# A change to a kernel

A Trainium2 kernel in Tile. Each change is traced through the code before it is run; then its result is given, and at the end why.

## The inputs

From the reference program:

~~~python
D_MODEL = 1024
BATCH = 1
SEQ = 512
DEPTH = 2
HEAD_DIM = 64
EPS = 1e-6
N_BRANCH = 3
CONV_WIDTH = D_MODEL
CONV_KERNEL = 31
RET_HEADS = 4
RET_QK_DIM = D_MODEL // RET_HEADS
RET_V_DIM = 2 * RET_QK_DIM
RET_CHUNK = 128
RET_THETA = 10000.0
ATTN_HEADS = D_MODEL // HEAD_DIM
ATTN_KV_HEADS = 4
ATTN_WINDOW = 128
ATTN_BLOCK = 128
ROPE_THETA = 500000.0
ROPE_DIM = HEAD_DIM // 4
IN_SPLITS = (
    2 * CONV_WIDTH,
    CONV_WIDTH,
    RET_HEADS * RET_QK_DIM,
    RET_HEADS * RET_QK_DIM,
    RET_HEADS * RET_V_DIM,
    RET_HEADS * RET_V_DIM,
    ATTN_HEADS * HEAD_DIM,
    ATTN_KV_HEADS * HEAD_DIM,
    ATTN_KV_HEADS * HEAD_DIM,
    ATTN_HEADS * HEAD_DIM,
    N_BRANCH * D_MODEL,
)
IN_WIDTH = sum(IN_SPLITS)
kernel_name = 'hybrid_conv_retention_swa_encoder'
_drawn_inputs = setup_inputs
def setup_inputs(seed: int = 0) -> dict:
    key = jax.random.key(seed)
    ks = jax.random.split(key, 18)
    nrm = jax.random.normal
    f32 = jnp.float32
    ret_base = jnp.log(-jnp.log1p(-(2.0 ** (-5.0 - jnp.arange(RET_HEADS, dtype=f32)))))
    return {
        'x': nrm(ks[0], (BATCH, SEQ, D_MODEL), f32),
        'norm_g': 1.0 + 0.02 * nrm(ks[1], (DEPTH, D_MODEL), f32),
        'w_in': nrm(ks[2], (DEPTH, D_MODEL, IN_WIDTH), f32) * D_MODEL ** -0.5,
        'b_gate': 0.1 * nrm(ks[3], (DEPTH, N_BRANCH * D_MODEL), f32),
        'conv_dw': nrm(ks[4], (DEPTH, CONV_KERNEL, CONV_WIDTH), f32) * CONV_KERNEL ** -0.5,
        'conv_b': 0.02 * nrm(ks[5], (DEPTH, CONV_WIDTH), f32),
        'conv_ln_g': 1.0 + 0.02 * nrm(ks[6], (DEPTH, CONV_WIDTH), f32),
        'conv_ln_b': 0.02 * nrm(ks[7], (DEPTH, CONV_WIDTH), f32),
        'ret_decay': ret_base + 0.05 * nrm(ks[8], (DEPTH, 2, RET_HEADS), f32),
        'q_norm_g': 1.0 + 0.02 * nrm(ks[9], (DEPTH, HEAD_DIM), f32),
        'k_norm_g': 1.0 + 0.02 * nrm(ks[10], (DEPTH, HEAD_DIM), f32),
        'attn_sink': 0.5 * nrm(ks[11], (DEPTH, ATTN_HEADS), f32),
        'w_conv_out': nrm(ks[12], (DEPTH, CONV_WIDTH, D_MODEL), f32) * CONV_WIDTH ** -0.5,
        'w_ret_out': nrm(ks[13], (DEPTH, RET_HEADS * RET_V_DIM, D_MODEL), f32) * (RET_HEADS * RET_V_DIM) ** -0.5,
        'w_attn_out': nrm(ks[14], (DEPTH, ATTN_HEADS * HEAD_DIM, D_MODEL), f32) * (ATTN_HEADS * HEAD_DIM) ** -0.5,
        'w_out': nrm(ks[15], (DEPTH, D_MODEL, D_MODEL), f32) * D_MODEL ** -0.5,
    }
def setup_inputs(seed=0):
    import zlib
    import numpy as np
    out = dict(_drawn_inputs(seed))
    spreads = {}
    factors = {'b_gate': 2.757,
     'conv_b': 5.323,
     'conv_ln_g': 8.0,
     'conv_ln_b': 8.0,
     'q_norm_g': 8.0,
     'k_norm_g': 8.0,
     'attn_sink': 8.0}
    for name, (base, spread) in spreads.items():
        noise = np.random.default_rng([zlib.crc32(name.encode()), seed]).standard_normal(out[name].shape)
        drawn = base * np.exp(spread * noise) if base else spread * noise
        out[name] = __import__('jax').numpy.asarray(drawn.astype(out[name].dtype))
    for name, factor in factors.items():
        out[name] = (out[name] * factor).astype(out[name].dtype)
    return out
~~~

## The kernel

This version passes the check below. Parts that the changes do not touch are left out, as marked.

~~~python
# ... lines 1 to 5 stand in the diff
import concourse.tile as tile
from concourse import mybir
from concourse.bass_utils import run_bass_kernel_spmd as _run
F32 = mybir.dt.float32
F32R = mybir.dt.float32r
AF = mybir.ActivationFunctionType
ALU = mybir.AluOpType
AX = mybir.AxisListType
PSUM = bass.MemoryType.PSUM
DEPTH, S, D, P = 2, 512, 1024, 128
NK = D // P
EPS = 1e-6
TAPS = 31
# ... lines 19 to 30 stand in the diff
    def __init__(self, a, b):
        self.t = (a, b)
    def __getitem__(self, k):
        return self.t[k // 4][:, k % 4, :]
class Builder:
    def __init__(self, tc, ctx, io):
        self.tc, self.nc, self.io = tc, tc.nc, io
        self.keys = []
        pool = lambda name, bufs, **kw: ctx.enter_context(tc.tile_pool(name=name, bufs=bufs, **kw))
        self.const = pool("const", 1)
# ... lines 41 to 45 left out
        self.whp = pool("whp", 3)
        self.wlp = pool("wlp", 3)
        self.small = pool("small", 2)
        self.psum = pool("psum", 8, space=PSUM)
        self.dram = pool("dram", 1, space=bass.MemoryType.DRAM)
# ... lines 51 to 59 stand in the diff
        return Pair(self.t8(name + "a", dt), self.t8(name + "b", dt))
    def t2(self, name, dt=F32):
        return self.mid.tile([P, S], dt, name=name, tag="t2")
    def ps(self, name):
        return self.psum.tile([P, S], F32, name=name, tag="ps")
    def load_w(self, i):
        if i < DEPTH * NSUB and i not in self.raw:
            t = self.rawp.tile([P, 1024], F32, name="wraw", tag="wraw")
            self.nc.sync.dma_start(out=t, in_=self.io["wpk"][i])
            self.raw[i] = t
    def split_w(self, i):
        if i < DEPTH * NSUB and i not in self.split:
            self.load_w(i)
            r = self.raw[i]
            wh = self.whp.tile([P, 1024], F32R, name="wh", tag="wh")
            wl = self.wlp.tile([P, 1024], F32R, name="wl", tag="wl")
            self.nc.scalar.copy(out=wh, in_=r)
            self.nc.vector.tensor_tensor(out=wl, in0=r, in1=wh.bitcast(F32), op=ALU.subtract)
            self.split[i] = (wh, wl)
    def weights(self, key):
        i = self.pos
        self.pos += 1
        self.keys.append(key)
        for j in range(i, i + 3):
            self.split_w(j)
        for j in range(i + 3, i + 6):
            self.load_w(j)
        return self.split.pop(i)
    def later(self, fn=None):
# ... lines 89 to 104 stand in the diff
        (ah, al), (bh, bl) = a, b
        self.mm(out, ah, bh, start, False)
        self.mm(out, ah, bl, False, False)
        self.mm(out, al, bh, False, stop)
    def coltile(self, col, evac):
        wh, wl = self.weights(("ct", self.l, col))
# ... lines 111 to 117 stand in the diff
        p = self.ps("pot")
        for k in range(NK):
            c = slice(k * P, (k + 1) * P)
            self.mm3(p, (wh[:, c], wl[:, c]), (src[0][k], src[1][k]), k == 0, k == NK - 1)
        self.later(lambda: evac(p))
    def tokens(self, kind, col, width, kper, evac):
        pt = [self.ps(f"ptk{t}") for t in range(4)]
        for kp in range(NK // kper):
            wh, wl = self.weights((kind, self.l, col, kp))
            for kk in range(kper):
                k = kp * kper + kk
# ... lines 129 to 135 stand in the diff
        if scale is None:
            nc.scalar.copy(out=hi, in_=src)
            nc.vector.tensor_tensor(out=lo, in0=src, in1=hi.bitcast(F32), op=ALU.subtract)
        else:
            nc.scalar.activation(out=hi, in_=src, func=AF.Copy, scale=scale)
            nc.vector.scalar_tensor_tensor(out=lo, in0=src, scalar=scale, in1=hi.bitcast(F32), op0=ALU.mult, op1=ALU.subtract)
    def token_sums(self, acc):
        p = self.ps("pss")
        for t in range(4):
            self.mm(p[:, t:t + 1], acc[:, t * P:(t + 1) * P], self.ones[:, 0:1], True, True)
        return p
    def token_rstd(self, p):
# ... lines 148 to 154 stand in the diff
            nc.vector.tensor_scalar(out=dg[:, t * P:(t + 1) * P], in0=self.ident, scalar1=r[:, t:t + 1], scalar2=None, op0=ALU.mult)
        return dg
    def spread(self, dg):
        p = self.ps("pbc")
        self.mm(p, self.ones, dg, True, True)
        return p
    def setup(self):
        nc, io = self.nc, self.io
        self.x = self.pair("x0")
        for k in range(NK):
            q = (nc.sync, nc.gpsimd)[k % 2]
            q.dma_start(out=self.x[k], in_=io["xT"][k])
        self.ones = self.const.tile([P, P], F32, name="ones")
# ... lines 168 to 174 stand in the diff
        self.ident = cst[:, K_ID:K_ID + P]
        self.mask = cst[:, K_MASK:K_MASK + 3 * P]
# ... lines 177 to 212 stand in the diff
        nc.scalar.activation(out=self.lg, in_=prm[:, O_RD:O_RD + 8], func=AF.Exp)
        nc.vector.tensor_scalar(out=self.lg[:, 0:4], in0=self.lg[:, 0:4], scalar1=-1.0, scalar2=None, op0=ALU.mult)
# ... lines 215 to 237 stand in the diff
        self.hilo(hi[:, base + 1, :], lo[:, base + 1, :], c)
    def toeplitz(self, h):
        nc = self.nc
        E = self.wide.tile([P, NTOE], F32, name="E", tag="wide")
        B = self.wide.tile([P, NTOE], F32, name="En", tag="wide")
        nc.sync.dma_start(out=E, in_=self.io["toe"][0])
        nc.sync.dma_start(out=B, in_=self.io["toe"][1])
        nc.scalar.activation(out=B, in_=B, func=AF.Copy, scale=self.lg[:, 4 + h:5 + h])
        nc.vector.scalar_tensor_tensor(out=E, in0=E, scalar=self.lg[:, h:h + 1], in1=B, op0=ALU.mult, op1=ALU.add)
        nc.scalar.activation(out=E, in_=E, func=AF.Exp)
        return E
    def conv_in(self, c):
        nc, prm = self.nc, self.prm
        hold = {}
        self.coltile(C_B + c * P, lambda p: hold.update(b=p))
        def evac(p):
# ... lines 254 to 261 stand in the diff
            w = prm[:, O_DW + c * TAPS + k:O_DW + c * TAPS + k + 1]
            if k == 0:
                nc.vector.tensor_scalar(out=self.y[c], in0=src, scalar1=w, scalar2=prm[:, O_CB + c:O_CB + c + 1], op0=ALU.mult, op1=ALU.add)
# ... lines 265 to 287 stand in the diff
            for kt in range(2):
                js = slice(j * P, (j + 1) * P)
                self.mm3(p, (qkh[:, 2 + kt, js], qkl[:, 2 + kt, js]), (qkh[:, kt, :], qkl[:, kt, :]), kt == 0, kt == 1)
            def sevac(p=p, j=j):
                pf = self.t2("pf")
                nc.vector.scalar_tensor_tensor(out=pf, in0=p, scalar=1.0 / 16.0, in1=E[:, 384 - j * P:896 - j * P], op0=ALU.mult, op1=ALU.mult)
                Ph.append(self.t2("Ph", F32R))
                Pl.append(self.t2("Pl", F32R))
                self.hilo(Ph[j], Pl[j], pf)
            old, self.pending = self.pending, sevac
            if old:
                old()
        gate = self.t8("gate")
        def gevac(p, kt):
            th = self.t2("th")
            nc.scalar.activation(out=th, in_=p, func=AF.Tanh, scale=0.5)
            nc.vector.scalar_tensor_tensor(out=gate[:, kt, :], in0=th, scalar=1.0, in1=p, op0=ALU.add, op1=ALU.mult)
# ... lines 305 to 307 left out
        mv = self.small.tile([P, 4, 2], F32, name="mv", tag="mv")
        on = self.t8("on")
        for t in range(4):
            for j in range(4):
                ts_ = slice(t * P, (t + 1) * P)
                self.mm3(pv[t], (Ph[j][:, ts_], Pl[j][:, ts_]), (vh[:, j, :], vl[:, j, :]), j == 0, j == 3)
            def pevac(t=t):
                st = self.small.tile([P, 6], F32, name="st", tag="st")
                nc.vector.bn_stats(out=st, in_=pv[t])
                nc.vector.bn_aggr(out=mv[:, t, :], in_=st)
            self.later(pevac)
        def norm():
            v = self.small.tile([P, 4], F32, name="gn_v", tag="gn_v")
            r = self.small.tile([P, 4], F32, name="gn_r", tag="gn_r")
            b = self.small.tile([P, 4], F32, name="gn_b", tag="gn_b")
            nc.vector.tensor_scalar(out=v, in0=mv[:, :, 1], scalar1=EPS, scalar2=None, op0=ALU.add)
            nc.gpsimd.tensor_tensor(out=r, in0=v, in1=self.mhalf[:, 0:4], op=ALU.pow)
# ... lines 325 to 337 stand in the diff
                nc.tensor.transpose(p[:, t * P:(t + 1) * P], on[:, t, kt * P:(kt + 1) * P], self.ident)
# ... lines 339 to 344 stand in the diff
                m = 2 * mp + mm
                p = self.ps("pro")
                for kt in range(4):
                    c = slice((mm * 4 + kt) * P, (mm * 4 + kt + 1) * P)
                    self.mm3(p, (wh[:, c], wl[:, c]), (ogh[:, kt, :], ogl[:, kt, :]), kt == 0, kt == 3)
                def oevac(p=p, m=m):
                    if h == 0:
                        nc.scalar.copy(out=self.merged[m], in_=p)
# ... lines 353 to 401 stand in the diff
            z = self.t2("z")
            th = self.t2("th")
            nc.vector.tensor_tensor(out=z, in0=y[k], in1=rb, op=ALU.mult)
            nc.vector.tensor_scalar(out=z, in0=z, scalar1=prm[:, O_LG + k:O_LG + k + 1], scalar2=prm[:, O_LB + k:O_LB + k + 1], op0=ALU.mult, op1=ALU.add)
            nc.scalar.activation(out=th, in_=z, func=AF.Tanh, scale=0.5)
            nc.vector.tensor_tensor(out=z, in0=z, in1=cg[k], op=ALU.mult)
# ... lines 408 to 416 stand in the diff
            c = O_BG + m
            nc.scalar.activation(out=th0[m], in_=p, func=AF.Tanh, scale=0.5, bias=prm[:, c:c + 1])
        def oevac(p, m):
            nc.vector.scalar_tensor_tensor(out=th0[m], in0=th0[m], scalar=1.0, in1=p, op0=ALU.add, op1=ALU.mult)
            nc.gpsimd.tensor_tensor(out=self.merged[m], in0=self.merged[m], in1=th0.pop(m), op=ALU.add)
# ... lines 422 to 427 stand in the diff
        for t in range(4):
            nc.scalar.copy(out=qn[:, 4 * t:4 * t + 4, :], in_=pt[t][:, :256].rearrange("p (h d) -> p h d", h=4))
        sq = scratch.rearrange("p a b -> p (a b)")[:, 0:1024]
        nc.scalar.activation(out=sq, in_=qn.rearrange("p a b -> p (a b)"), func=AF.Square)
        v = self.small.tile([P, 16], F32, name="qk_v", tag="qk_v")
        r = self.small.tile([P, 16], F32, name="qk_r", tag="qk_r")
        nc.vector.tensor_reduce(out=v, in_=sq.rearrange("p (a b) -> p a b", b=64), axis=AX.X, op=ALU.add)
        nc.vector.tensor_scalar(out=v, in0=v, scalar1=1.0 / 64, scalar2=EPS, op0=ALU.mult, op1=ALU.add)
        nc.gpsimd.tensor_tensor(out=r, in0=v, in1=self.mhalf, op=ALU.pow)
        nc.vector.tensor_tensor(out=qn, in0=qn, in1=r.unsqueeze(2).to_broadcast([P, 16, 64]), op=ALU.mult)
        nc.vector.tensor_tensor(out=qn, in0=qn, in1=gain.unsqueeze(1).to_broadcast([P, 16, 64]), op=ALU.mult)
        q4 = qn.rearrange("p (t h) d -> p t h d", t=4)
        uw = self.t2("rot")
# ... lines 441 to 443 left out
        nc.vector.tensor_tensor(out=u, in0=q4[:, :, :, 0:16], in1=rc, op=ALU.mult)
        for o in (0, 8):
            rs = self.rs[:, :, o:o + 8].unsqueeze(2).to_broadcast([P, 4, 4, 8])
            nc.vector.tensor_tensor(out=w[:, :, :, o:o + 8], in0=q4[:, :, :, 8 - o:16 - o], in1=rs, op=ALU.mult)
        nc.vector.tensor_tensor(out=q4[:, :, :, 0:16], in0=u, in1=w, op=ALU.add)
        return qn
    def transposes(self, stage, dst, eng):
        nc = self.nc
        st = stage.rearrange("p a b -> p (a b)").rearrange("p (a b) -> p a b", b=P)
        for t in range(4):
            p = self.ps("ptq")
            for h in range(4):
                nc.tensor.transpose(p[:, h * P:(h + 1) * P], st[:, 4 * t + h, :], self.ident)
            d = dst[:, :, t * P:(t + 1) * P]
            s = p.rearrange("p (h q) -> p h q", h=4)
            if eng == "act":
# ... lines 460 to 466 stand in the diff
        st = {}
        def kvevac(pt):
            for t in range(4):
                v = pt[t][:, 256:512].rearrange("p (g d) -> p g d", g=4)
                nc.scalar.copy(out=V[:, t, :, 0:64], in_=v)
                nc.vector.tensor_tensor(out=V[:, t, :, 64:128], in0=v, in1=V[:, t, :, 0:64].bitcast(F32), op=ALU.subtract)
            sh = self.t8("sh")
            sl = self.t8("sl")
            kn = self.qk_norm(pt, prm[:, O_KG:O_KG + 64], sh)
            dup = kn.unsqueeze(2).to_broadcast([P, 16, 2, 64])
            v4 = lambda s: s.rearrange("p a b -> p (a b)").rearrange("p (a c b) -> p a c b", c=2, b=64)
            nc.scalar.copy(out=v4(sh).bitcast(F32R), in_=dup)
            nc.vector.tensor_tensor(out=v4(sl).bitcast(F32R), in0=dup, in1=v4(sh), op=ALU.subtract)
            st["k"] = (sh, sl)
        def qevac(pt):
            sq = self.t8("stq")
            qn = self.qk_norm(pt, prm[:, O_QG:O_QG + 64], sq)
            s3 = sq.rearrange("p a b -> p (a b)").rearrange("p (a b) -> p a b", b=P)
# ... lines 485 to 521 stand in the diff
            moff = (b0 - (n - 1)) * P
            sc = self.wide.tile([P, 4, 385], F32, name="sc", tag="wide")
            m = self.small.tile([P, 4], F32, name="sm_m", tag="sm_m")
            nm = self.small.tile([P, 4], F32, name="sm_n", tag="sm_n")
            den = self.small.tile([P, 4], F32, name="sm_d", tag="sm_d")
            nc.gpsimd.tensor_copy(out=sc[:, :, w:w + 1], in_=prm[:, O_SINK + 4 * g:O_SINK + 4 * g + 4].unsqueeze(2))
            ps = []
            for h in range(4):
                p = self.ps("psa")
                lhs = qT[:, h, n * P:(n + 1) * P]
                self.mm(p[:, :w], lhs, kTh[:, g, b0 * P:b1 * P], True, False)
                self.mm(p[:, :w], lhs, kTl[:, g, b0 * P:b1 * P], False, True)
                ps.append(p)
            def soft():
                for h in range(4):
                    sk = prm[:, O_SINK + 4 * g + h:O_SINK + 4 * g + h + 1]
# ... lines 538 to 546 left out
        def C(i):
# ... lines 548 to 554 left out
            for p in pp:
                hi = self.t2("pth", F32R)
                lo = self.t2("ptl", F32R)
                self.hilo(hi, lo, p)
                pts.append((hi, lo))
        def Dv(i):
            g, n = steps[i]
            sc, b0, b1, pts = info.pop(i)
            p = self.ps("pao")
            nb = b1 - b0
            for b in range(nb):
                for q in range(2):
                    self.mm(p, V[:, b0 + b, g, :], pts[b][q], b == 0 and q == 0, b == nb - 1 and q == 1)
            def evac():
                tmp = self.t2("tmp")
                nc.scalar.copy(out=tmp[0:64, :], in_=p[64:128, :])
                pv_ = p.rearrange("p (c e q) -> p c e q", c=2, e=2)
                tv = tmp.rearrange("p (c e q) -> p c e q", c=2, e=2)
                half = og.t[g // 2][:, 2 * (g % 2):2 * (g % 2) + 2, n * P:(n + 1) * P]
                for e in range(2):
                    nc.vector.tensor_tensor(out=half[64 * e:64 * e + 64], in0=pv_[0:64, :, e, :], in1=tv[0:64, :, e, :], op=ALU.add)
                if n == 3:
# ... lines 577 to 604 stand in the diff
        og = self.og
        ogh = self.pair("ogh2", F32R)
        ogl = self.pair("ogl2", F32R)
        for k in range(8):
            self.hilo(ogh[k], ogl[k], og[k], 0.5)
        mh = self.pair("mh", F32R)
        ml = self.pair("ml", F32R)
        def oevac(p, m):
            t = self.t2("mt")
            nc.vector.scalar_tensor_tensor(out=t, in0=self.g2[m], scalar=1.0, in1=p, op0=ALU.add, op1=ALU.mult)
            nc.vector.tensor_tensor(out=t, in0=t, in1=self.merged[m], op=ALU.add)
            self.hilo(mh[m], ml[m], t, 0.5)
        for m in range(8):
            self.outtile("oa", m, (ogh, ogl), lambda p, m=m: oevac(p, m))
        self.flush()
        last = l == DEPTH - 1
        src = self.io["xT"] if l == 0 else self.xd[l - 1]
        xs = {}
        def load_x(m):
            if m < 8:
                xs[m] = self.t2("xr")
                nc.sync.dma_start(out=xs[m], in_=src[m])
        load_x(0)
# ... lines 628 to 639 stand in the diff
        self.flush()
def pack_weights(keys, w_in, w_co, w_ro, w_ao, w_o):
    out = np.empty((len(keys), P, 1024), np.float32)
    outs = {"oc": w_co, "oa": w_ao, "ow": w_o}
    for i, key in enumerate(keys):
        kind, l = key[0], key[1]
        if kind == "ct":
            b = w_in[l][:, key[2]:key[2] + P].reshape(8, P, P).transpose(1, 0, 2)
        elif kind == "xs":
            _, _, col, kp = key
            b = w_in[l][kp * 256:(kp + 1) * 256, col:col + 512].reshape(2, P, 512).transpose(1, 0, 2)
        elif kind == "q":
            _, _, col, kp = key
            b = w_in[l][kp * 512:(kp + 1) * 512, col:col + 256].reshape(4, P, 256).transpose(1, 0, 2)
        elif kind == "or":
            _, _, h, mp = key
            b = w_ro[l][h * 512:(h + 1) * 512, mp * 256:(mp + 1) * 256].reshape(4, P, 2, P).transpose(1, 2, 0, 3)
        else:
            b = outs[kind][l][:, key[2] * P:(key[2] + 1) * P].reshape(8, P, P).transpose(1, 0, 2)
        out[i] = b.reshape(P, 1024)
    return out
def pack_params(i):
    prm = np.empty((DEPTH, P, NPRM), np.float32)
# ... lines 663 to 669 stand in the diff
        prm[l, :, O_LB:O_DW] = cols(i["conv_ln_b"][l])
        prm[l, :, O_DW:O_QG] = i["conv_dw"][l].reshape(TAPS, NK, P).transpose(2, 1, 0).reshape(P, -1)
        prm[l, :, O_QG:O_KG] = rows(i["q_norm_g"][l])
        prm[l, :, O_KG:O_SINK] = rows(i["k_norm_g"][l])
# ... lines 674 to 680 stand in the diff
    def angles(theta, half):
        inv = (np.float64(theta) ** (-(np.arange(half, dtype=f) / f(half))).astype(np.float64)).astype(f)
        return pos[:, None] * inv[None, :]
    a = angles(10000.0, P)
    cst[:, K_COS:K_COS + S] = np.cos(a).T
    cst[:, K_SIN:K_SIN + S] = np.sin(a).T
    cst[:, K_ID:K_ID + P] = np.eye(P, dtype=f)
    p, c = np.arange(P)[:, None], np.arange(P)[None, :]
    cst[:, K_MASK:K_MASK + P] = np.where(c >= p, 0.0, -1e30)
    cst[:, K_MASK + 2 * P:K_MASK + 3 * P] = np.where(c <= p, 0.0, -1e30)
    a = angles(500000.0, 8).reshape(4, P, 8).transpose(1, 0, 2)
# ... lines 692 to 704 stand in the diff
        "cst": cst,
        "toe": toe,
    }
    shapes = {k: v.shape for k, v in arrays.items()}
    shapes["wpk"] = (DEPTH * NSUB, P, 1024)
    nc = bacc.Bacc("TRN2", target_bir_lowering=False, num_devices=1)
    io = {k: nc.dram_tensor(k, s, F32, kind="ExternalInput").ap() for k, s in shapes.items()}
    io["out"] = nc.dram_tensor("out", (NK, P, S), F32, kind="ExternalOutput").ap()
    with tile.TileContext(nc) as tc, ExitStack() as ctx:
        if MANUAL:
            ctx.enter_context(tc.manual_schedule())
        b = Builder(tc, ctx, io)
        b.setup()
        for l in range(DEPTH):
            b.layer(l)
    assert len(b.keys) == DEPTH * NSUB, len(b.keys)
# ... lines 721 to 723 left out
~~~

## The check

Each version is built for the chip and then run in the instruction-level simulator with its race detector on. The run must end, and the outputs must be finite and agree with the reference within bounds. A version can fail by a data race, a semaphore race, a deadlock, NaN or inf, wrong values, a read of memory that it has not written, or a refusal by the build. The simulator fills memory that was never written with NaN and refuses most reads of bytes that still belong to an earlier tile. Tile gives a tile its slot at its first write; tiles of one tag take their slots in the order in which the code first writes them, while other ready work may be reordered; a deadlock over slots is found when the kernel is built.

## Change 1, to the kernel above

~~~diff
--- before.py
+++ after.py
@@ -1,5 +1,4 @@
-from collections import deque
-from contextlib import ExitStack
+from contextlib import ExitStack, contextmanager
 import numpy as np
 import concourse.bacc as bacc
 import concourse.bass as bass
@@ -19,12 +18,15 @@
 PADW = S + TAPS - 1
 HALF_TAPS = TAPS // 2
 MANUAL = False
+TAP_OFFSET = 400
+LN_OFFSET = 0
 C_A, C_B, C_GATE = 0, 1024, 2048
 R_Q, R_K, R_V, R_GATE = 3072, 4096, 5120, 7168
 A_Q, A_K, A_GATE, G_LOGIT = 9216, 10240, 10752, 11776
-O_NG, O_BG, O_CB, O_LG, O_LB, O_DW = 0, 8, 32, 40, 48, 56
-O_QG, O_KG, O_SINK, O_RD, NPRM = 304, 368, 432, 448, 456
-K_COS, K_SIN, K_ID, K_MASK, K_RC, K_RS, NCST = 0, 512, 1024, 1152, 1536, 1600, 1664
+O_BG, O_CB, O_LG, O_LB, O_DW = 0, 24, 32, 40, 48
+O_QG, O_KG, O_SINK, O_RD, NPRM = 296, 360, 424, 440, 448
+K_COS, K_SIN, K_ID, K_MASK, K_RC, K_RS, K_NG = 0, 512, 1024, 1152, 1536, 1600, 1664
+NCST = K_NG + DEPTH * NK
 NTOE = 896
 NSUB = 156
 class Pair:
@@ -51,9 +53,7 @@
         self.raw = {}
         self.split = {}
         self.pos = 0
-        self.bg = deque()
         self.pending = None
-        self.rate = 0
     def t8(self, name, dt=F32):
         return self.big.tile([P, 4, S], dt, name=name, tag="t8")
     def pair(self, name, dt=F32):
@@ -89,16 +89,14 @@
         old, self.pending = self.pending, fn
         if old:
             old()
-        self.pump(self.rate)
     def flush(self):
         self.later()
-    def pump(self, n):
-        while n > 0 and self.bg:
-            self.bg.popleft()()
-            n -= 1
-    def drain(self):
-        while self.bg:
-            self.bg.popleft()()
+    @contextmanager
+    def background(self, offset):
+        old = self.tc.cur_priority
+        self.tc.cur_priority = old + offset
+        yield
+        self.tc.cur_priority = old
     def mm(self, out, a, b, start, stop):
         self.nc.tensor.matmul(out, lhsT=a, rhs=b, start=start, stop=stop)
     def mm3(self, out, a, b, start, stop):
@@ -111,7 +109,7 @@
         p = self.ps("pct")
         for k in range(NK):
             c = slice(k * P, (k + 1) * P)
-            self.mm3(p, (wh[:, c], wl[:, c]), (self.hh[k], self.hl[k]), k == 0, k == NK - 1)
+            self.mm3(p, (wh[:, c], wl[:, c]), (self.src[0][k], self.src[1][k]), k == 0, k == NK - 1)
         self.later(lambda: evac(p))
     def outtile(self, name, m, src, evac):
         wh, wl = self.weights((name, self.l, m))
@@ -129,7 +127,7 @@
                 c = slice(kk * width, (kk + 1) * width)
                 for t in range(4):
                     tt = slice(t * P, (t + 1) * P)
-                    self.mm3(pt[t][:, :width], (self.hh[k][:, tt], self.hl[k][:, tt]), (wh[:, c], wl[:, c]), k == 0, k == NK - 1)
+                    self.mm3(pt[t][:, :width], (self.src[0][k][:, tt], self.src[1][k][:, tt]), (wh[:, c], wl[:, c]), k == 0, k == NK - 1)
             self.later((lambda: evac(pt)) if kp == NK // kper - 1 else None)
     def hilo(self, hi, lo, src, scale=None):
         nc = self.nc
@@ -148,7 +146,7 @@
         nc = self.nc
         v = self.small.tile([P, 4], F32, name="tr_v", tag="tr_v")
         nc.vector.tensor_scalar(out=v, in0=p[:, 0:4], scalar1=1.0 / D, scalar2=EPS, op0=ALU.mult, op1=ALU.add)
-        r = self.small.tile([P, 4], F32, name="tr_r", tag="tr_r")
+        r = self.rstd = self.small.tile([P, 4], F32, name="tr_r", tag="tr_r")
         nc.gpsimd.tensor_tensor(out=r, in0=v, in1=self.mhalf[:, 0:4], op=ALU.pow)
         dg = self.t2("diag")
         for t in range(4):
@@ -168,7 +166,7 @@
         nc.vector.memset(self.ones, 1.0)
         self.mhalf = self.const.tile([P, 16], F32, name="mhalf")
         nc.vector.memset(self.mhalf, -0.5)
-        cst = self.const.tile([P, NCST], F32, name="cst")
+        cst = self.cst = self.const.tile([P, NCST], F32, name="cst")
         nc.gpsimd.dma_start(out=cst, in_=io["cst"])
         self.cos = cst[:, K_COS:K_COS + S]
         self.sin = cst[:, K_SIN:K_SIN + S]
@@ -177,36 +175,53 @@
         self.rc = cst[:, K_RC:K_RC + 64].rearrange("p (t d) -> p t d", t=4)
         self.rs = cst[:, K_RS:K_RS + 64].rearrange("p (t d) -> p t d", t=4)
         self.xd = [self.dram.tile([NK, P, S], F32, name=f"xd{l}") for l in range(DEPTH - 1)]
-        self.acc = None
+        self.new_input(0)
         for k in range(NK):
-            self.square_add(k)
-    def square_add(self, k):
-        nc = self.nc
+            self.take(k)
+    def new_input(self, l):
+        self.ng = self.cst[:, K_NG + l * NK:K_NG + (l + 1) * NK]
+        self.uh = self.pair("uh", F32R)
+        self.ul = self.pair("ul", F32R)
+        self.acc = self.t2("acc")
+    def take(self, k):
+        nc = self.nc
+        u = self.t2("u")
+        nc.vector.tensor_scalar(out=u, in0=self.x[k], scalar1=self.ng[:, k:k + 1], scalar2=None, op0=ALU.mult)
+        self.hilo(self.uh[k], self.ul[k], u)
         if k == 0:
-            self.acc = self.t2("acc")
             nc.scalar.activation(out=self.acc, in_=self.x[k], func=AF.Square)
         else:
             sq = self.t2("sq")
             nc.scalar.activation(out=sq, in_=self.x[k], func=AF.Square)
             nc.vector.tensor_tensor(out=self.acc, in0=self.acc, in1=sq, op=ALU.add)
     def layer(self, l):
-        nc = self.nc
         self.l = l
-        prm = self.prm = self.const.tile([P, NPRM], F32, name=f"prm{l}", tag="prm")
-        nc.gpsimd.dma_start(out=prm, in_=self.io["prm"][l])
+        self.prm = self.const.tile([P, NPRM], F32, name=f"prm{l}", tag="prm")
+        self.nc.gpsimd.dma_start(out=self.prm, in_=self.io["prm"][l])
         self.flush()
-        pss = self.token_sums(self.acc)
-        if l == 0:
-            for j in range(3):
-                self.split_w(j)
-        dg = self.token_rstd(pss)
+        self.merged = self.pair("merged")
+        self.head(0, first=True)
+        for h in range(1, 4):
+            self.head(h)
+        self.conv_finish()
+        self.attention()
+        self.finish()
+    def normalise(self):
+        nc = self.nc
+        dg = self.token_rstd(self.token_sums(self.acc))
         pr = self.spread(dg)
+        self.cosr = self.t2("cosr")
+        self.sinr = self.t2("sinr")
+        nc.vector.tensor_tensor(out=self.cosr, in0=self.cos, in1=pr, op=ALU.mult)
+        nc.vector.tensor_tensor(out=self.sinr, in0=self.sin, in1=pr, op=ALU.mult)
         self.hh = self.pair("hh", F32R)
         self.hl = self.pair("hl", F32R)
         for k in range(NK):
             h = self.t2("h")
-            nc.vector.scalar_tensor_tensor(out=h, in0=self.x[k], scalar=prm[:, O_NG + k:O_NG + k + 1], in1=pr, op0=ALU.mult, op1=ALU.mult)
+            nc.vector.scalar_tensor_tensor(out=h, in0=self.x[k], scalar=self.ng[:, k:k + 1], in1=pr, op0=ALU.mult, op1=ALU.mult)
             self.hilo(self.hh[k], self.hl[k], h)
+    def derive(self):
+        nc, prm = self.nc, self.prm
         nc.vector.tensor_scalar(out=prm[:, O_BG:O_BG + 24], in0=prm[:, O_BG:O_BG + 24], scalar1=0.5, scalar2=None, op0=ALU.mult)
         nc.vector.tensor_scalar(out=prm[:, O_DW:O_DW + 248], in0=prm[:, O_DW:O_DW + 248], scalar1=0.5, scalar2=None, op0=ALU.mult)
         self.lg = self.small.tile([P, 8], F32, name="lg", tag="lg")
@@ -215,23 +230,15 @@
         self.pads = self.padp.tile([P, 2, PADW], F32, name="pads", tag="pads")
         nc.gpsimd.memset(self.pads[:, :, 0:HALF_TAPS], 0.0)
         nc.gpsimd.memset(self.pads[:, :, HALF_TAPS + S:PADW], 0.0)
-        self.merged = self.pair("merged")
         self.y = self.pair("y")
-        self.rate = 5
-        for h in range(4):
-            self.head(h)
-        self.rate = 8
-        self.conv_finish()
-        self.rate = 0
-        self.attention()
-        self.finish()
-    def rotary(self, p1, p2, hi, lo, base):
+    def rotary(self, p1, p2, hi, lo, base, cs):
         nc = self.nc
         a, b, c, d = (self.t2(f"rot{i}") for i in "abcd")
-        nc.vector.tensor_tensor(out=a, in0=p1, in1=self.cos, op=ALU.mult)
-        nc.vector.tensor_tensor(out=d, in0=p1, in1=self.sin, op=ALU.mult)
-        nc.vector.tensor_tensor(out=b, in0=p2, in1=self.sin, op=ALU.mult)
-        nc.vector.tensor_tensor(out=c, in0=p2, in1=self.cos, op=ALU.mult)
+        cos, sin = cs
+        nc.vector.tensor_tensor(out=a, in0=p1, in1=cos, op=ALU.mult)
+        nc.vector.tensor_tensor(out=d, in0=p1, in1=sin, op=ALU.mult)
+        nc.vector.tensor_tensor(out=b, in0=p2, in1=sin, op=ALU.mult)
+        nc.vector.tensor_tensor(out=c, in0=p2, in1=cos, op=ALU.mult)
         nc.vector.tensor_tensor(out=a, in0=a, in1=b, op=ALU.subtract)
         nc.vector.tensor_tensor(out=c, in0=c, in1=d, op=ALU.add)
         self.hilo(hi[:, base, :], lo[:, base, :], a)
@@ -254,8 +261,10 @@
             th = self.t2("th")
             nc.scalar.activation(out=th, in_=hold["b"], func=AF.Tanh, scale=0.5)
             nc.vector.scalar_tensor_tensor(out=self.pads[:, c % 2, HALF_TAPS:HALF_TAPS + S], in0=th, scalar=1.0, in1=p, op0=ALU.add, op1=ALU.mult)
+            with self.background(TAP_OFFSET):
+                self.taps(c)
         self.coltile(C_A + c * P, evac)
-    def taps(self, cs):
+    def taps(self, c):
         nc, prm = self.nc, self.prm
         def tap(c, k):
             src = self.pads[:, c % 2, k:k + S]
@@ -265,23 +274,38 @@
             else:
                 nc.vector.scalar_tensor_tensor(out=self.y[c], in0=src, scalar=w, in1=self.y[c], op0=ALU.mult, op1=ALU.add)
         for k in range(TAPS):
-            for c in cs:
-                self.bg.append(lambda c=c, k=k: tap(c, k))
-    def head(self, h):
-        nc = self.nc
+            tap(c, k)
+    def filler(self):
+        if self.fill:
+            for f in self.fill.pop(0):
+                f()
+    def head(self, h, first=False):
+        nc = self.nc
+        if h == 0:
+            CA = self.conv_in
+            c = lambda *cs: [lambda k=k: CA(k) for k in cs]
+            self.fill = [c(0), c(1), c(2), c(3), c(4), c(5), [], c(6), c(7), [], [lambda: self.CG(0), lambda: self.CG(1)], [lambda: self.CG(2)]]
+        self.src = (self.uh, self.ul) if first else (self.hh, self.hl)
         qkh = self.t8("qkh", F32R)
         qkl = self.t8("qkl", F32R)
         hold = []
+        cs = lambda: (self.cosr, self.sinr) if first else (self.cos, self.sin)
         for base, col in ((0, R_Q), (2, R_K)):
             self.coltile(col + h * 256, lambda p: hold.append(p))
-            self.coltile(col + h * 256 + P, lambda p, base=base: self.rotary(hold.pop(), p, qkh, qkl, base))
+            if first and base == 0:
+                self.normalise()
+            self.coltile(col + h * 256 + P, lambda p, base=base: self.rotary(hold.pop(), p, qkh, qkl, base, cs()))
+        if first:
+            self.derive()
         vh = self.t8("vh", F32R)
         vl = self.t8("vl", F32R)
         def vevac(pt):
             for t in range(4):
-                self.hilo(vh[:, t, :], vl[:, t, :], pt[t])
+                self.hilo(vh[:, t, :], vl[:, t, :], pt[t], self.rstd[:, t:t + 1] if first else None)
         self.tokens("xs", R_V + h * 512, 512, 2, vevac)
+        self.src = (self.hh, self.hl)
         E = self.toeplitz(h)
+        self.filler()
         Ph, Pl = [], []
         for j in range(4):
             p = self.ps("psc")
@@ -325,13 +349,14 @@
             nc.vector.scalar_tensor_tensor(out=b, in0=mv[:, :, 0], scalar=-1.0, in1=r, op0=ALU.mult, op1=ALU.mult)
             for t in range(4):
                 nc.scalar.activation(out=on[:, t, :], in_=pv[t], func=AF.Identity, scale=r[:, t:t + 1], bias=b[:, t:t + 1])
-        self.conv_in(2 * h)
+        self.flush()
         norm()
+        self.filler()
         ogh = self.t8("ogh", F32R)
         ogl = self.t8("ogl", F32R)
-        self.conv_in(2 * h + 1)
+        if h == 3:
+            self.conv_stats()
         self.flush()
-        self.taps((2 * h, 2 * h + 1))
         for kt in range(4):
             p = self.ps("ptr")
             for t in range(4):
@@ -339,6 +364,7 @@
             og = self.t2("og")
             nc.vector.tensor_tensor(out=og, in0=p, in1=gate[:, kt, :], op=ALU.mult)
             self.hilo(ogh[:, kt, :], ogl[:, kt, :], og, 0.5)
+        self.filler()
         for mp in range(4):
             wh, wl = self.weights(("or", self.l, h, mp))
             for mm in range(2):
@@ -353,49 +379,47 @@
                     else:
                         nc.vector.tensor_tensor(out=self.merged[m], in0=self.merged[m], in1=p, op=ALU.add)
                 self.later(oevac)
-    def conv_finish(self):
-        nc, prm = self.nc, self.prm
-        y = self.y
-        cg = self.pair("cg")
-        def gevac(p, k):
+    def CG(self, k):
+        nc = self.nc
+        if k == 0:
+            self.cg = self.pair("cg")
+        cg = self.cg
+        def evac(p):
             nc.scalar.activation(out=cg[k], in_=p, func=AF.Tanh, scale=0.5)
             nc.vector.scalar_tensor_tensor(out=cg[k], in0=cg[k], scalar=1.0, in1=p, op0=ALU.add, op1=ALU.mult)
-        def g1evac(p, m):
+        self.coltile(C_GATE + k * P, evac)
+    def G1(self, m):
+        nc, prm = self.nc, self.prm
+        def evac(p):
             th = self.t2("th")
             c = O_BG + 8 + m
             nc.scalar.activation(out=th, in_=p, func=AF.Tanh, scale=0.5, bias=prm[:, c:c + 1])
             nc.vector.scalar_tensor_tensor(out=self.merged[m], in0=th, scalar=1.0, in1=self.merged[m], op0=ALU.add, op1=ALU.mult)
-        CG = lambda k: self.coltile(C_GATE + k * P, lambda p: gevac(p, k))
-        G1 = lambda m: self.coltile(G_LOGIT + D + m * P, lambda p: g1evac(p, m))
-        for k in range(5):
-            CG(k)
-        self.drain()
+        self.coltile(G_LOGIT + D + m * P, evac)
+    def conv_stats(self):
+        nc, y = self.nc, self.y
         s = self.t2("ysum")
-        nc.vector.tensor_tensor(out=s, in0=y[0], in1=y[1], op=ALU.add)
-        for k in range(2, 8):
-            nc.vector.tensor_tensor(out=s, in0=s, in1=y[k], op=ALU.add)
-        CG(5)
-        CG(6)
-        pm = self.ps("pmean")
-        self.mm(pm, self.ones, s, True, True)
         a = self.t2("vsum")
-        for k in range(8):
-            nc.vector.scalar_tensor_tensor(out=y[k], in0=pm, scalar=-1.0 / D, in1=y[k], op0=ALU.mult, op1=ALU.add)
-            if k == 0:
-                nc.scalar.activation(out=a, in_=y[k], func=AF.Square)
-            else:
-                sq = self.t2("sq")
-                nc.scalar.activation(out=sq, in_=y[k], func=AF.Square)
-                nc.vector.tensor_tensor(out=a, in0=a, in1=sq, op=ALU.add)
-        CG(7)
-        G1(0)
-        G1(1)
-        pss = self.token_sums(a)
-        dg = self.token_rstd(pss)
-        G1(2)
-        pr = self.spread(dg)
-        rb = self.t2("rb")
-        nc.scalar.copy(out=rb, in_=pr)
+        with self.background(LN_OFFSET):
+            nc.vector.tensor_tensor(out=s, in0=y[0], in1=y[1], op=ALU.add)
+            for k in range(2, 8):
+                nc.vector.tensor_tensor(out=s, in0=s, in1=y[k], op=ALU.add)
+            pm = self.ps("pmean")
+            self.mm(pm, self.ones, s, True, True)
+            for k in range(8):
+                nc.vector.scalar_tensor_tensor(out=y[k], in0=pm, scalar=-1.0 / D, in1=y[k], op0=ALU.mult, op1=ALU.add)
+                if k == 0:
+                    nc.scalar.activation(out=a, in_=y[k], func=AF.Square)
+                else:
+                    sq = self.t2("sq")
+                    nc.scalar.activation(out=sq, in_=y[k], func=AF.Square)
+                    nc.vector.tensor_tensor(out=a, in0=a, in1=sq, op=ALU.add)
+            pr = self.spread(self.token_rstd(self.token_sums(a)))
+            self.rb = self.t2("rb")
+            nc.scalar.copy(out=self.rb, in_=pr)
+    def conv_finish(self):
+        nc, prm = self.nc, self.prm
+        y, cg, rb = self.y, self.cg, self.rb
         self.ygh = self.pair("ygh", F32R)
         self.ygl = self.pair("ygl", F32R)
         def fin(k):
@@ -408,9 +432,14 @@
             nc.vector.scalar_tensor_tensor(out=z, in0=th, scalar=1.0, in1=z, op0=ALU.add, op1=ALU.mult)
             self.hilo(self.ygh[k], self.ygl[k], z, 0.25)
         for k in range(8):
+            if k < 5:
+                self.CG(3 + k)
+            elif k == 5:
+                self.flush()
             fin(k)
-            if k < 5:
-                G1(3 + k)
+        for m in range(8):
+            self.G1(m)
+        self.kv_q0()
         th0 = {}
         def g0evac(p, m):
             th0[m] = self.t2("th")
@@ -422,6 +451,8 @@
         for m in range(8):
             self.coltile(G_LOGIT + m * P, lambda p, m=m: g0evac(p, m))
             self.outtile("oc", m, (self.ygh, self.ygl), lambda p, m=m: oevac(p, m))
+            if m == 3:
+                self.k_transposes()
     def qk_norm(self, pt, gain, scratch):
         nc = self.nc
         qn = self.padp.tile([P, 16, 64], F32, name="qn", tag="pads")
@@ -460,7 +491,7 @@
                 nc.scalar.copy(out=d, in_=s)
             else:
                 nc.vector.tensor_copy(out=d, in_=s)
-    def attention(self):
+    def kv_q0(self):
         nc, prm = self.nc, self.prm
         self.V = self.t8("V", F32R)
         V = self.V.rearrange("p t (g d) -> p t g d", g=4)
@@ -485,37 +516,38 @@
             nc.scalar.copy(out=s3[:, :, 0:64].bitcast(F32R), in_=qn)
             nc.vector.tensor_tensor(out=s3[:, :, 64:128].bitcast(F32R), in0=qn, in1=s3[:, :, 0:64], op=ALU.subtract)
             st["q"] = sq
+        self.qevac = qevac
+        self.st = st
+        self.tokens("xs", A_K, 512, 2, kvevac)
+        self.Q(0)
+    def Q(self, g):
+        self.tokens("q", A_Q + g * 256, 256, 4, self.qevac)
+    def k_transposes(self):
+        self.kTh = self.t8("kTh", F32R)
+        self.transposes(self.st["k"][0], self.kTh, "act")
+        self.kTl = self.t8("kTl", F32R)
+        self.transposes(self.st["k"][1], self.kTl, "dve")
+    def attention(self):
+        nc, prm = self.nc, self.prm
+        V, st, kTh, kTl = self.V.rearrange("p t (g d) -> p t g d", g=4), self.st, self.kTh, self.kTl
+        Q = self.Q
         sg = {}
         def agevac(p, c):
             sg[c] = self.t2("sg")
             nc.scalar.activation(out=sg[c], in_=p, func=AF.Tanh, scale=0.5)
             nc.vector.scalar_tensor_tensor(out=sg[c], in0=sg[c], scalar=1.0, in1=p, op0=ALU.add, op1=ALU.mult)
-        self.g2 = None
         def g2evac(p, m):
             c = O_BG + 16 + m
             nc.scalar.activation(out=self.g2[m], in_=p, func=AF.Tanh, scale=0.5, bias=prm[:, c:c + 1])
         AG = lambda c: self.coltile(A_GATE + c * P, lambda p: agevac(p, c))
         G2 = lambda m: self.coltile(G_LOGIT + 2 * D + m * P, lambda p: g2evac(p, m))
-        Q = lambda g: self.tokens("q", A_Q + g * 256, 256, 4, qevac)
-        self.tokens("xs", A_K, 512, 2, kvevac)
-        Q(0)
         self.g2 = self.pair("g2")
-        AG(0)
-        AG(1)
-        self.flush()
-        kTh = self.t8("kTh", F32R)
-        kTl = self.t8("kTl", F32R)
-        self.transposes(st["k"][0], kTh, "act")
-        self.transposes(st["k"][1], kTl, "dve")
         self.og = self.pair("oga")
         og = self.og
         steps = [(g, n) for g in range(4) for n in range(4)]
         info = {}
         def A(i):
             g, n = steps[i]
-            if n == 0:
-                st["qT"] = self.t8("qT", F32R)
-                self.transposes(st["q"], st["qT"], "act")
             qT = st["qT"]
             b0, b1 = max(0, n - 1), min(4, n + 2)
             w = (b1 - b0) * P
@@ -577,28 +609,31 @@
                     for c in (2 * g, 2 * g + 1):
                         nc.gpsimd.tensor_tensor(out=og[c], in0=og[c], in1=sg.pop(c), op=ALU.mult)
             return evac
-        fill = {}
-        for g in range(4):
-            if g < 3:
-                fill[4 * g] = [lambda g=g: G2(2 * g)]
-                fill[4 * g + 1] = [lambda g=g: Q(g + 1)]
-                fill[4 * g + 2] = [lambda g=g: AG(2 * g + 2)]
-                fill[4 * g + 3] = [lambda g=g: AG(2 * g + 3), lambda g=g: G2(2 * g + 1)]
-            else:
-                fill[4 * g + 2] = [lambda: G2(6)]
-                fill[4 * g + 3] = [lambda: G2(7)]
+        def T():
+            st["qT"] = self.t8("qT", F32R)
+            self.transposes(st["q"], st["qT"], "act")
+        ag = lambda c: lambda: AG(c)
+        g2 = lambda c: lambda: G2(c)
+        q = lambda g: lambda: Q(g)
+        fill = [[ag(0)], [q(1)], [ag(1)], [g2(0)], [ag(2)], [q(2)], [ag(3)], [g2(1)], [ag(4), g2(2)], [q(3)], [ag(5)], [g2(3)],
+                [ag(6)], [ag(7)], [g2(4)], [g2(5)], [g2(6)]]
+        T()
         for i in range(17):
             soft = A(i) if i < 16 else None
             if i > 0:
                 C(i - 1)
             if soft:
                 soft()
-            for f in fill.get(i, []):
+            if i % 4 == 3 and i < 15:
+                self.flush()
+                T()
+            for f in fill[i]:
                 f()
             if i > 0:
                 e = Dv(i - 1)
                 self.flush()
                 e()
+        G2(7)
         self.flush()
     def finish(self):
         nc, l = self.nc, self.l
@@ -628,12 +663,13 @@
         load_x(1)
         if not last:
             self.x = self.pair("xn")
+            self.new_input(l + 1)
         def wevac(p, m):
             dst = xs[m] if last else self.x[m]
             nc.vector.tensor_tensor(out=dst, in0=xs.pop(m), in1=p, op=ALU.add)
             nc.gpsimd.dma_start(out=(self.io["out"] if last else self.xd[l])[m], in_=dst)
             if not last:
-                self.square_add(m)
+                self.take(m)
         for m in range(8):
             load_x(m + 2)
             self.outtile("ow", m, (mh, ml), lambda p, m=m: wevac(p, m))
@@ -663,7 +699,6 @@
     cols = lambda a: a.reshape(-1, P).T
     rows = lambda a: np.broadcast_to(a.reshape(1, -1), (P, a.size))
     for l in range(DEPTH):
-        prm[l, :, O_NG:O_BG] = cols(i["norm_g"][l])
         prm[l, :, O_BG:O_CB] = cols(i["b_gate"][l])
         prm[l, :, O_CB:O_LG] = cols(i["conv_b"][l])
         prm[l, :, O_LG:O_LB] = cols(i["conv_ln_g"][l])
@@ -674,7 +709,7 @@
         prm[l, :, O_SINK:O_RD] = rows(i["attn_sink"][l])
         prm[l, :, O_RD:NPRM] = rows(i["ret_decay"][l])
     return prm
-def shape_constants():
+def constants(norm_g):
     f = np.float32
     cst = np.zeros((P, NCST), f)
     pos = np.arange(S, dtype=f)
@@ -692,13 +727,14 @@
     cs, sn = np.cos(a), np.sin(a)
     cst[:, K_RC:K_RC + 64] = np.concatenate([cs, cs], 2).reshape(P, 64)
     cst[:, K_RS:K_RS + 64] = np.concatenate([-sn, sn], 2).reshape(P, 64)
+    cst[:, K_NG:] = norm_g.reshape(-1, P).T
     d = np.arange(NTOE, dtype=f)[None, :] - np.arange(P, dtype=f)[:, None] - f(384)
     toe = np.stack([np.maximum(d, 0), np.minimum(d, 0)]).astype(f)
     return cst, toe
 def kernel(x, norm_g, w_in, b_gate, conv_dw, conv_b, conv_ln_g, conv_ln_b, ret_decay,
            q_norm_g, k_norm_g, attn_sink, w_conv_out, w_ret_out, w_attn_out, w_out):
     arr = {k: np.asarray(v) for k, v in locals().items()}
-    cst, toe = shape_constants()
+    cst, toe = constants(arr["norm_g"])
     arrays = {
         "xT": np.ascontiguousarray(arr["x"][0].T).reshape(NK, P, S),
         "prm": pack_params(arr),
~~~

### Trace

1. The diff, in order.
   - Imports and constants: `deque` goes and `contextmanager` comes. Parameter offsets shift by 8. `K_NG` adds 16 columns to `cst`.
   - The `bg` queue, `pump` and `drain` go. `background` shifts `tc.cur_priority`.
   - `coltile` and `tokens` read `self.src`. `token_rstd` keeps `self.rstd`.
   - `new_input`/`take` write `uh`, `ul` (t8), `acc` and `u` (t2).
   - `layer` is split into `normalise` and `derive`, which write `cosr`, `sinr` (t2), `hh`, `hl`, `pads`.
   - `conv_in` emits its taps directly. `filler` distributes conv and gate tiles.
   - `conv_stats` moves into head 3, and `rb` becomes `self.rb`.
   - `conv_finish` has a new order. `kv_q0` and `k_transposes` run before and inside the oc loop.
   - Attention gets a 17-entry `fill` and `T()`.
   - `finish` calls `new_input` and `take`. The packers follow.

2. Offsets. `O_BG=0`, +24=24, +8=32, 40, 48, +248=296, +64=360, 424, +16=440, +8=448. These match `O_CB` to `NPRM`. `norm_g.reshape(-1, P).T` is [128,16], `NCST`=1680, and column l*8+k holds features k*128..; `self.ng[:, k:k + 1]` reads those. The cst DMA precedes `self.new_input(0)` in `setup`, so its writer comes before its first read.

3. Is the weight count still 156? q/k 16, v 16, retention gate 16, or 16, conv 16, CG 8, G1 8, G0 8, oc 8, kv 4, Q 8, AG 8, G2 8, oa 8, ow 8. The sum is 156. Conv 0..7 come from `fill`. CG 0..2 come from `fill`, and CG 3..7 from `if k < 5: self.CG(3 + k)`. The host packs by recorded key, so a changed order carries through.

4. Head 0 arithmetic. q and k use u = x·g without the token factor; `cosr = cos*pr` and `sinr = sin*pr` put the factor on the token column, which is the free axis in q/k. V has tokens on partitions, and `hilo(..., self.rstd[:, t:t + 1] ...)` scales by the [P,1] column of token group t. Both forms equal the normalised product. Is the scale operand legal? `toeplitz` already gives a Copy activation an AP scale, and the Vector engine takes [P,1] scalars by the Trainium skill's VectorE page. Could `self.rstd` be the LayerNorm value when vevac runs? `conv_stats` runs only in head 3; vevac is emitted at head 0's first filler coltile. Closed.

5. Does a deferred rotary see `cosr`? `normalise()` stands after the first coltile. The second coltile runs the held `hold.append`, and the rotary is emitted later with `cs()`. `self.cosr` is bound by then, and both multiplies are emitted. The new multiplies read one PSUM tensor (`pr`) and one SBUF tensor, within the one-PSUM-input limit.

6. Does anything use prm before `derive`? Before it, head 0 runs only q/k coltiles and `normalise`, which reads `self.ng`. `toeplitz` needs `self.lg` and comes after. Taps use the halved `O_DW` columns, also after. `self.fill` is built when h == 0.

7. Filler trips. Head 0 takes conv 0, 1, 2; head 1 takes 3, 4, 5; head 2 takes [], 6, 7; head 3 takes [], CG 0/1, CG 2. conv 7 leaves its evac pending, and the first `self.later(oevac)` of head 2 emits it with taps(7). In head 3 `conv_stats` reads y[0..7], all emitted. Its `pmean`, `pss`, `pbc` join one pending CG tile: four banks of eight. `ogh`'s transposes follow a `flush`.

8. Pads hazard: conv c+2 writes parity c%2 while taps(c) may be delayed by priority 400. The taps are emitted inside conv c's evac, before conv 2+c's evac, so the overlap is a tracked WAR and the order holds whatever the priority. The middle trip c=3 writes pads[1] after the 31 reads of taps(1); the last, c=7, after taps(5).

9. Can delayed taps deadlock slots? y's halves are t8 tiles first written at tap(0,0) and tap(4,0). Tiles of a tag take slots in code order, so the earliest unfinished instruction never finds its slot taken by a later tile. What remains is whether program order fits. The bufs of t8, t2 and pads are left out, so a comparison serves.
   - Old attention at Q(3): hh, hl, merged 6, V 1, kT 2, qT 1, g2 2, og 2, stq 1 = 15 t8.
   - New conv part at the first k transpose: hh, hl, merged 6, ygh, ygl 4, V, sh, sl, stq 4, kTh 1 = 15. `sh` then ends before kTl, again 15.
   - New head 0: uh, ul, hh, hl 8 plus qkh, qkl, vh, vl = 12; while `normalise` runs x 2 + 8 = 10.
   - Finish: mh, ml 4, xn 2, uh, ul 4 = 10.
   
   No rise over the old maximum.

10. t2 pressure. `cosr`/`sinr` end with head 0's k rotary, before Ph/Pl. `rb` lives through head 3's or tiles and fin, with og or z/th beside it; Ph/Pl are dead then. sg peaks at 3, against 4 in the old fill. No longer chain appears. `qn` takes the pads tag only after every tap has been emitted, and layer 1's `pads` comes after the last `qn`.

11. conv_finish. fin(3) needs CG(3): issued at k=0, evacuated when CG(4) is called at k=1. fin(4) reads CG(4), evacuated at k=2. fin(5) onward needs CG(5) to CG(7): the `flush` at k==5 emits the last. G1(m)'s evac multiplies merged[m] after head 3's `oevac`, emitted by the first CG call. G0 adds afterwards, as before.

12. kv and transposes. The evac of `self.Q(0)` is emitted by the first G0 coltile. kvevac is emitted inside Q(0), so `self.st["k"]` exists at m == 3. `T()` before the loop reads `st["q"]`, set. In the loop Q(1) is at i=1, T at i=3; Q(2) at 5, T at 7; Q(3) at 9, T at 11, each behind a flush. A(3) has emitted its matmuls before `st["qT"]` is rebound, and A(4) reads the new one.

13. fill has 12+5=17 entries for i=0..16. AG 2g and 2g+1 are issued by i=0,2 / 4,6 / 8,10 / 12,13; the pops occur at i=4,8,12,16, after the flush. At i=1 PSUM holds the pending AG(0) tile, 4 psa and pp tiles for two blocks: within 8. G2(7) is followed by a flush. Closed.

14. Layer change. `new_input(1)` rebinds uh, ul, acc before any take. `wevac` writes self.x[m], then take(m) reads it. The last flush in finish emits take(7), and acc is complete before layer 1's `token_sums`. `self.src` is set anew in head 0.

15. `background` returns `cur_priority` to `old`, so later instructions compete with block instructions on priority. Priorities choose among ready instructions, and the recorded dependencies remain. The Trainium skill does not say how ties are broken.

16. No fault was found. The riskiest new access is the delayed tap reading `pads` against the write of conv c+2; it closes by `self.taps(c)` being emitted inside the same evac, before the next write of that parity. What stays open is slot room in pools whose sizes are left out, where the counts do not exceed the old ones. The forecast is a pass.

Verdict before the run: it passes the check (chance of passing: 80 in 100).

### Result

The version passed the check.

## Why change 1 passed

A near version read memory that it had not written, or went out of bounds:

~~~text
RuntimeError: Attempt to read data for sbuf tensor mv_832 (id: 137) accessed memory that's partially uninitialized
~~~

From that version to this one:

~~~diff
--- before.py
+++ after.py
@@ -350,4 +350,5 @@
             for t in range(4):
                 nc.scalar.activation(out=on[:, t, :], in_=pv[t], func=AF.Identity, scale=r[:, t:t + 1], bias=b[:, t:t + 1])
+        self.flush()
         norm()
         self.filler()
~~~

The place that could break most easily is the group norm in `head`. The loop over `t` ends with `self.later(pevac)`, and `later` emits only the previous callback. After t=3, `pevac(3)` is therefore still pending, and `mv[:, 3, :]` has no writer in the program. The kernel before the change called `self.conv_in(2 * h)` ahead of `norm()`, whose first coltile's `self.later` emitted `pevac(3)`. Change 1 removes that call, and the `self.flush()` put in its place does the same job.

`norm()` first reads `mv[:, :, 1]`, all four token groups. Without the flush, groups 0 to 2 are written and group 3 is not. `pevac(3)` would come only at the next `later`, in head 0 the conv tile of `self.filler()`, after the read. The near version differs only by this line, and its message names `mv_832` as "partially uninitialized", which fits one missing group of four.

The rule comes from the code: Tile orders recorded accesses, and a read traced before its write has no write to wait for. The message confirms the unwritten read in the simulator. On a chip (not run), group 3 would likely be normalised with stale statistics.

The trace in hindsight. The forecast was right, but the deciding line was never examined. Step 1 omits that `self.flush()` takes the place of `self.conv_in(2 * h)`, and no step follows `pevac(3)` or `mv`; step 7 mentions only the later flush before the transposes. Step 16 is false: "The riskiest new access is the delayed tap reading `pads`". The near version's run shows the riskier one to be `norm()` reading `mv`, whereas the pads overlap is an ordinary tracked WAR. The counts in steps 3, 9, 12 and 13 recount correctly. Step 3's gate tiles and step 13's pp tiles rest on left-out lines, and step 9 compares totals because pool sizes are left out. The pass settles those slot doubts for the build only.

To carry over. When a change removes or moves a call that also emitted a deferred callback, check that every pending write is emitted before the next code that reads its tile, above all the last trip of the loop that queues callbacks.
